# A change to a kernel

A Trainium2 kernel in Tile for eight cores. Each change is traced through the code before it is run; then its result is given, and at the end why.

## The inputs

From the reference program:

~~~python
D_MODEL = 1024
BATCH = 1
SEQ = 1024
DEPTH = 1
GRID_W = 64
CTX_LEN = 256
EPS = 1e-6
GDN_HEADS = 8
GDN_DK = 128
GDN_DV = 128
GDN_WIDTH = GDN_HEADS * GDN_DV
CONV_K = 5
CHUNK = 64
DIFF_HEADS = 8
DIFF_DQK = D_MODEL // DIFF_HEADS // 2
DIFF_DV = 2 * DIFF_DQK
DIFF_QK_WIDTH = 2 * DIFF_HEADS * DIFF_DQK
DIFF_V_WIDTH = DIFF_HEADS * DIFF_DV
Q_BLOCK = 128
ROPE_THETA = 10000.0
IN_SIZES = (3 * GDN_WIDTH, GDN_WIDTH, 2 * GDN_HEADS, 2 * GDN_HEADS,
            DIFF_QK_WIDTH, DIFF_QK_WIDTH, DIFF_V_WIDTH, DIFF_V_WIDTH, 2 * D_MODEL)
IN_COLS = 4 * GDN_WIDTH + 4 * GDN_HEADS + 2 * DIFF_QK_WIDTH + 2 * DIFF_V_WIDTH + 2 * D_MODEL
kernel_name = 'hybrid_gdn_diffattn_prefix_block'
_drawn_inputs = setup_float32
def setup_float32(seed: int = 0) -> dict:
    key = jax.random.key(0)
    ks = jax.random.split(key, 21)
    def nrm(k, shape, s):
        return jax.random.normal(k, shape, jnp.float32) * s
    dt = jnp.exp(jax.random.uniform(ks[8], (DEPTH, 2, GDN_HEADS), jnp.float32,
                                    minval=math.log(1e-3), maxval=math.log(1e-1)))
    return {
        'x': nrm(ks[0], (BATCH, SEQ, D_MODEL), 1.0),
        'c': nrm(ks[1], (BATCH, D_MODEL), 1.0),
        'ctx': nrm(ks[2], (BATCH, CTX_LEN, D_MODEL), 1.0),
        'c_ctx': nrm(ks[3], (D_MODEL,), 1.0),
        'w_ada': nrm(ks[4], (DEPTH, D_MODEL, 3 * D_MODEL), D_MODEL ** -0.5),
        'b_ada': nrm(ks[5], (DEPTH, 3 * D_MODEL), 0.01),
        'w_in': nrm(ks[6], (DEPTH, D_MODEL, IN_COLS), D_MODEL ** -0.5),
        'conv_w': nrm(ks[7], (DEPTH, CONV_K, 3 * GDN_WIDTH), CONV_K ** -0.5),
        'a_log': jnp.log(jax.random.uniform(ks[9], (DEPTH, 2, GDN_HEADS), jnp.float32, minval=1.0, maxval=16.0)),
        'dt_bias': dt + jnp.log(-jnp.expm1(-dt)),
        'gdn_norm_w': 1.0 + nrm(ks[10], (DEPTH, GDN_DV), 0.02),
        'q_norm_w': 1.0 + nrm(ks[11], (DEPTH, DIFF_DQK), 0.02),
        'k_norm_w': 1.0 + nrm(ks[12], (DEPTH, DIFF_DQK), 0.02),
        'lambda_q1': nrm(ks[13], (DEPTH, DIFF_DQK), 0.1),
        'lambda_k1': nrm(ks[14], (DEPTH, DIFF_DQK), 0.1),
        'lambda_q2': nrm(ks[15], (DEPTH, DIFF_DQK), 0.1),
        'lambda_k2': nrm(ks[16], (DEPTH, DIFF_DQK), 0.1),
        'diff_norm_w': 1.0 + nrm(ks[17], (DEPTH, DIFF_DV), 0.02),
        'w_oa': nrm(ks[18], (DEPTH, GDN_WIDTH, D_MODEL), GDN_WIDTH ** -0.5),
        'w_ob': nrm(ks[19], (DEPTH, DIFF_V_WIDTH, D_MODEL), DIFF_V_WIDTH ** -0.5),
        'w_out': nrm(ks[20], (DEPTH, D_MODEL, D_MODEL), D_MODEL ** -0.5),
    }
def setup_float32(seed=0):
    import zlib
    import numpy as np
    out = dict(_drawn_inputs(seed))
    spreads = {}
    factors = {'ctx': 2.907,
     'b_ada': 6.133,
     'gdn_norm_w': 8.0,
     'q_norm_w': 8.0,
     'k_norm_w': 8.0,
     'lambda_q1': 8.0,
     'lambda_k1': 8.0,
     'lambda_q2': 8.0,
     'lambda_k2': 8.0,
     'diff_norm_w': 8.0}
    for name, (base, spread) in spreads.items():
        noise = np.random.default_rng([zlib.crc32(name.encode()), seed]).standard_normal(out[name].shape)
        drawn = base * np.exp(spread * noise) if base else spread * noise
        out[name] = jnp.asarray(drawn.astype(out[name].dtype))
    for name, factor in factors.items():
        out[name] = (out[name] * factor).astype(out[name].dtype)
    return out
def setup_inputs():
    return {k: jnp.asarray(v).astype(jnp.bfloat16) for k, v in setup_float32(0).items()}
~~~

## The kernel

This version passes the check below. Parts that the changes do not touch are left out, as marked.

~~~python
import contextlib
import numpy as np
import ml_dtypes
import concourse.bass as bass
from concourse import mybir
F32 = mybir.dt.float32
F16 = mybir.dt.float16
BF = mybir.dt.bfloat16
AF = mybir.ActivationFunctionType
OP = mybir.AluOpType
AX = mybir.AxisListType
SMALL = (1, 2, 4, 8, 16)
GROUPS = ((0, 4), (4, 3), (7, 3))
def input_shard_spec():
    ax = ("core_a", "core_b", "hbm")
    return {"w_ada": (None, None, ax), "b_ada": (None, ax)}
def _consts():
    p = np.arange(128)
    eye = np.eye(128)
    uf = (p[:, None] <= p[None, :]).astype(np.float64)
    ca = np.concatenate([eye, uf, uf.T], 1).astype(np.float16)
    q = np.arange(32)
    def lvl(m):
        bi = q // m
        return ((bi[:, None] % 2 == 1) & (bi[None, :] == bi[:, None] - 1)).astype(np.float64)
    cols = []
    for m in SMALL:
        cols += [np.tile(-lvl(m), (4, 1)), np.tile(-lvl(m).T, (4, 1))]
    cols += [np.tile(np.eye(32), (4, 1))]
# ... lines 30 to 42 left out
def kernel(tc, ins, outs):
    nc = tc.nc
    out = outs[0]
    V, S, G, T, D = nc.vector, nc.scalar, nc.gpsimd, nc.tensor, nc.sync
    RG = [list(range(8))]
# ... lines 48 to 51 left out
    with es:
        cp = es.enter_context(tc.sbuf_pool(name="cp", bufs=1))
        wk = es.enter_context(tc.sbuf_pool(name="wk", bufs=2))
# ... lines 55 to 57 left out
        def ps(dt=F32):
            return pg.tile([128, 512 if dt == F32 else 1024], dt, name="g", tag="g")
        def eb():
            return pb.tile([128, 512], F32, name="s", tag="s")[:]
        def bc(a, n):
            return a.unsqueeze(len(a.shape)).broadcast_to(list(a.shape) + [n])
        def cpy(eng, out_, in_):
            if eng is S:
                S.activation(out=out_, in_=in_, func=AF.Copy)
            else:
                eng.tensor_copy(out=out_, in_=in_)
        win = ins["w_in"][0].rearrange("(k p) c -> p k c", p=128)
        cc = cp.tile([128, 8, 2], BF, name="cc")
        D.dma_start(out=cc[:, :, 0], in_=ins["c"][0].rearrange("(k p) -> p k", p=128))
        D.dma_start(out=cc[:, :, 1], in_=ins["c_ctx"][:].rearrange("(k p) -> p k", p=128))
        wada = cp.tile([128, 8, 384], BF, name="wada", tag="KU")
        D.dma_start(out=wada[:], in_=ins["w_ada"][0].rearrange("(k p) c -> p k c", p=128))
        bada = cp.tile([128, 3], BF, name="bada")
        D.dma_start(out=bada[:], in_=ins["b_ada"][0].rearrange("(j p) -> p j", p=128))
        ca = cp.tile([128, 384], F16, name="ca")
        G.dma_start(out=ca[:], in_=nc.inline_tensor(ca_np, name="cac")[:])
        x_sb = cp.tile([128, 10, 1024], BF, name="x_sb", tag="B")
        D.dma_start(out=x_sb[:, 0:2, :], in_=ins["ctx"][0].rearrange("(t p) d -> p t d", p=128))
        def load_x(t):
            return D.dma_start(out=x_sb[:, 2 + t:4 + t, :],
                               in_=ins["x"][0, t * 128:(t + 2) * 128, :].rearrange("(t p) d -> p t d", p=128))
# ... lines 84 to 86 left out
        U = (ca[:, 128:256], ca[:, 256:384])
        ones = cp.tile([128, 128], F16, name="ones")
        V.memset(ones[:], 1.0)
        onesb = cp.tile([128, 1], BF, name="onesb")
        V.memset(onesb[:], 1.0)
        qz = cp.tile([128, 2, 8, 128], F16, name="qz")
        V.memset(qz[64:128, 0], 0.0)
        V.memset(qz[0:64, 1], 0.0)
        kaug = cp.tile([128, 2, 1280], F16, name="kaug")
# ... lines 96 to 99 left out
        nmp = cp.tile([128, 2, 65], F16, name="nmp")
        V.memset(nmp[:], 0.0)
        kvb = cp.tile([128, 10, 258], F16, name="kvb")
        V.memset(kvb[:, :, 256:258], 1.0)
        mhalf = cp.tile([128, 40], F32, name="mhalf")
        V.memset(mhalf[:], -0.5)
        def powm(out_, in_, n):
            G.tensor_tensor(out=out_, in0=in_, in1=mhalf[:, 0:n], op=OP.pow)
        tcc = sm.tile([128, 16], F32, name="tcc")
        ccf = cc[:].rearrange("p k c -> p (k c)")
        S.activation(out=tcc[:], in_=ccf, func=AF.Tanh, scale=0.5)
        csil = cp.tile([128, 8, 2], F16, name="csil")
        V.scalar_tensor_tensor(out=csil[:].rearrange("p k c -> p (k c)"), in0=tcc[:], scalar=1.0, in1=ccf,
                               op0=OP.add, op1=OP.mult)
# ... lines 114 to 118 left out
        ada_m = cp.tile([128, 3, 2], F32, name="ada_m")
        V.scalar_tensor_tensor(out=ada_m[:], in0=pa[:, 0:6].rearrange("p (j c) -> p j c", c=2), scalar=0.5,
                               in1=bada[:].unsqueeze(2).broadcast_to([128, 3, 2]), op0=OP.mult, op1=OP.add)
        gate_t = cp.tile([128, 6], F32, name="gate_t")
        gi = V.tensor_copy(out=gate_t[:], in_=ada_m[:].rearrange("p j c -> p (j c)"))
        xd = load_x(4)
        tc.add_manual_dep(xd.ins, gi.ins.name, mybir.DependencyInfo(mybir.DependencyClass.Sync, mybir.DependencyReason.DATA),
                          reason="ada first")
        load_x(6)
        wall = cp.tile([128, 8, 1284], BF, name="wall", tag="W")
# ... lines 129 to 131 left out
        wgt = wall[:, :, 1024:1280]
        wab4 = wall[:, :, 1280:1284]
        def load_cols(dst, base):
            D.dma_start(out=dst, in_=win[:, :, bass.ds(pid * 128 + base, 128)])
        wab = cp.tile([128, 8, 4, 8], BF, name="wab")
        D.dma_start(out=wab[:], in_=win[:, :, 4096:4128].rearrange("p k (a h) -> p k a h", h=8))
        load_cols(wq[:, :, 1, :], 1024)
        cw = cp.tile([15, 128], BF, name="cw")
        D.dma_start(out=cw[:], in_=ins["conv_w"][0].rearrange("j (g c) -> (j g) c", g=3)[:, bass.ds(pid * 128, 128)])
        adt = cp.tile([128, 2, 2], BF, name="adt")
        D.dma_start(out=adt[:, 0, :], in_=ins["a_log"][0].rearrange("d h -> h d")[bass.ds(pid, 1), :][0].partition_broadcast(128))
        D.dma_start(out=adt[:, 1, :], in_=ins["dt_bias"][0].rearrange("d h -> h d")[bass.ds(pid, 1), :][0].partition_broadcast(128))
        cbf = cp.tile([128, 384], BF, name="cbf")
# ... lines 145 to 147 left out
        cb = cp.tile([128, 1376], F16, name="cb")
# ... lines 149 to 156 left out
        gains = cp.tile([128, 2, 64], BF, name="gains")
        D.dma_start(out=gains[:, 0, :], in_=ins["q_norm_w"][0].partition_broadcast(128))
        D.dma_start(out=gains[:, 1, :], in_=ins["k_norm_w"][0].partition_broadcast(128))
        lamv = cp.tile([128, 4, 64], BF, name="lamv")
        for i, n in enumerate(("lambda_q1", "lambda_k1", "lambda_q2", "lambda_k2")):
            D.dma_start(out=lamv[:, i, :], in_=ins[n][0].partition_broadcast(128))
        nrmw = cp.tile([128, 2], BF, name="nrmw")
        D.dma_start(out=nrmw[:, 0:1], in_=ins["gdn_norm_w"][0].unsqueeze(1))
        D.dma_start(out=nrmw[:, 1:2], in_=ins["diff_norm_w"][0].unsqueeze(1))
        x_mine = cp.tile([128, 1024], BF, name="x_mine")
# ... lines 167 to 169 left out
        cosT = cb[:, 352:864].rearrange("p (t e) -> p t e", t=8)
        sinT = cb[:, 864:1376].rearrange("p (t e) -> p t e", t=8)
        identb = cbf[:, 0:128]
        mneg = (cbf[:, 128:256], cbf[:, 256:384])
        ss = cp.tile([128, 10], F32, name="ss")
        rstd = cp.tile([128, 10], F32, name="rstd")
        dg = cp.tile([128, 10, 128], F16, name="dg", tag="dg")
        def stats(t0):
            for t in (t0, t0 + 1):
                junk = wk.tile([128, 1024], BF, name="junk", tag="w25")
                if t % 2 == 0:
                    S.activation(out=junk[:], in_=x_sb[:, t, :], func=AF.Square, accum_out=ss[:, t:t + 1])
                else:
                    V.scalar_tensor_tensor(out=junk[:], in0=x_sb[:, t, :], scalar=1.0, in1=x_sb[:, t, :],
                                           op0=OP.mult, op1=OP.mult, accum_out=ss[:, t:t + 1])
            sl = slice(t0, t0 + 2)
            V.tensor_scalar(out=ss[:, sl], in0=ss[:, sl], scalar1=1.0 / 1024, scalar2=1e-6, op0=OP.mult, op1=OP.add)
            powm(rstd[:, sl], ss[:, sl], 2)
        def diags(t0):
            for u in (t0, t0 + 1):
                V.tensor_scalar(out=dg[:, u, :], in0=ident, scalar1=rstd[:, u:u + 1], scalar2=None, op0=OP.mult)
        hT = cp.tile([128, 8, 1280], F16, name="hT", tag="E")
        ada = cp.tile([128, 8, 6], F32, name="ada")
        adav = ada[:].rearrange("p r (j c) -> p (r j) c", c=2)
        sc1 = cp.tile([128, 8, 2], F32, name="sc1")
        def hT_block(t0, nt):
            ci = 1 if t0 == 0 else 0
            for k in range(8):
# ... lines 198 to 209 left out
        ET = mybir.EngineType
# ... lines 211 to 230 left out
        cbuf = cp.tile([128, 3 * 1288 + 1920], F16, name="cbuf", tag="C")
# ... lines 232 to 234 left out
        cwT = cp.tile([128, 15], F32, name="cwT")
        adf = cp.tile([128, 2, 2], F32, name="adf")
# ... lines 237 to 246 left out
        ab = cp.tile([128, 10, 4], F32, name="ab")
        V.tensor_copy(out=ab[:].rearrange("p t a -> p (t a)"), in_=pab[:, 0:40])
# ... lines 249 to 252 left out
        sil = cp.tile([128, 3, 1280], F16, name="sil", tag="H")
        blocks = ((0, 256, 2), (256, 512, 262), (768, 512, 774))
        def proj(g):
            for bi, (b0, n, r0) in enumerate(blocks):
                if g == 0 and b0 == 0:
                    continue
                pp = eb()
                for k in range(8):
                    T.matmul(pp[:, 0:n], lhsT=wq[:, k, g, :], rhs=hT[:, k, b0:b0 + n], start=(k == 0), stop=(k == 7))
                cpy(S if bi % 2 else V, raw[:, g, r0:r0 + n], pp[:, 0:n])
        def conv(g):
            for (b0, n, r0) in blocks:
# ... lines 265 to 270 left out
                th = wk.tile([128, 512], F16, name="th")
# ... lines 272 to 275 left out
        nat = cp.tile([128, 3, 10, 128], F16, name="nat")
        def natural(g, eng):
            for (c0, n) in ((0, 5), (5, 5)) if g else ((2, 4), (6, 4)):
                pt = ps(F16)
                for i in range(n):
                    T.transpose(pt[:, i * 128:(i + 1) * 128], sil[:, g, (c0 + i) * 128:(c0 + i + 1) * 128], ident)
                cpy(eng, nat[:, g, c0:c0 + n, :], pt[:, 0:n * 128].rearrange("p (c e) -> p c e", e=128))
        proj(1)
        negA = cp.tile([128, 2], F32, name="negA")
        S.activation(out=negA[:], in_=adf[:, 0, :], func=AF.Exp)
        V.tensor_scalar(out=negA[:], in0=negA[:], scalar1=-1.0, scalar2=None, op0=OP.mult)
        xa = cp.tile([128, 10, 2], F32, name="xa")
        V.tensor_tensor(out=xa[:], in0=ab[:, :, 0:2], in1=adf[:, 1, :].unsqueeze(1).broadcast_to([128, 10, 2]), op=OP.add)
        xab = cp.tile([128, 10, 2], F32, name="xab")
        V.scalar_tensor_tensor(out=xab[:], in0=xa[:], scalar=-1.0, in1=xa[:], op0=OP.mult, op1=OP.max)
        S.activation(out=xab[:], in_=xab[:], func=AF.Exp, scale=-1.0)
        S.activation(out=xab[:], in_=xab[:], func=AF.Ln, bias=1.0)
        V.scalar_tensor_tensor(out=xa[:], in0=xa[:], scalar=0.0, in1=xab[:], op0=OP.max, op1=OP.add)
        V.tensor_tensor(out=xa[:], in0=xa[:], in1=negA[:].unsqueeze(1).broadcast_to([128, 10, 2]), op=OP.mult)
        gh = cp.tile([128, 10, 2], F16, name="gh")
        V.tensor_scalar(out=gh[:], in0=xa[:], scalar1=-60000.0, scalar2=None, op0=OP.max)
        beta = cp.tile([128, 10, 2], F32, name="beta")
        S.activation(out=beta[:], in_=ab[:, :, 2:4], func=AF.Tanh, scale=0.5)
        V.tensor_scalar(out=beta[:], in0=beta[:], scalar1=0.5, scalar2=0.5, op0=OP.mult, op1=OP.add)
# ... lines 300 to 303 left out
        ngc = cp.tile([128, 10, 2], F32, name="ngc")
        gcv = pc[:, 0:20].rearrange("p (d c) -> p c d", d=2)
        V.tensor_scalar(out=ngc[:], in0=gcv, scalar1=-1.0, scalar2=None, op0=OP.mult)
        ekd = cp.tile([128, 10, 2], F32, name="ekd")
        V.tensor_tensor(out=ekd[:], in0=pc[:, 20:40].rearrange("p (c d) -> p c d", d=2), in1=ngc[:], op=OP.add)
        egl = cp.tile([128, 10, 2], F32, name="egl")
        S.activation(out=egl[:], in_=pc[:, 20:40].rearrange("p (c d) -> p c d", d=2), func=AF.Exp)
        egc = cp.tile([128, 10, 2], F32, name="egc")
        S.activation(out=egc[:], in_=ngc[:], func=AF.Exp, scale=-1.0)
        S.activation(out=ekd[:], in_=ekd[:], func=AF.Exp)
        kbs = cp.tile([128, 10, 2], F32, name="kbs")
        V.tensor_scalar(out=kbs[:], in0=egc[:], scalar1=-2.0, scalar2=None, op0=OP.mult)
        k_i = conv(1)
        DT = cp.tile([128, 10, 2, 128], F16, name="DT", tag="DT")
# ... lines 318 to 331 left out
        DTb = cp.tile([128, 10, 2, 128], F16, name="DTb", tag="DTb")
# ... lines 333 to 335 left out
        ssk = cp.tile([128, 2, 10], F32, name="ssk")
        rk = cp.tile([128, 10], F32, name="rk")
        rq = cp.tile([128, 10], F32, name="rq")
        def norms(g):
            c0 = 0 if g else 2
            sq = wk.tile([128, 1280], BF, name="sq", tag="w25")
            for (b0, n, r0) in blocks:
                if g or b0:
                    V.tensor_tensor(out=sq[:, b0:b0 + n], in0=sil[:, g, b0:b0 + n], in1=sil[:, g, b0:b0 + n], op=OP.mult)
            pn = ps()
            for c in range(c0, 10):
                T.matmul(pn[:, c:c + 1], lhsT=sq[:, c * 128:(c + 1) * 128], rhs=onesb[:], start=True, stop=True)
            V.tensor_scalar(out=ssk[:, g, c0:], in0=pn[:, c0:10], scalar1=4e-6, scalar2=1.0 if g else 128.0, op0=OP.add, op1=OP.mult)
        norms(1)
        rk2 = cp.tile([128, 10], F32, name="rk2")
        vsc = cp.tile([128, 10], F32, name="vsc")
        V.reciprocal(out=rk2[:], in_=ssk[:, 1, :])
        XPA = cp.tile([128, 4, 10, 2, 128], F16, name="XPA", tag="B")
# ... lines 354 to 360 left out
        KU = cp.tile([128, 10, 2, 512], F16, name="KU", tag="KU")
        kdq, uw = KU[:, :, :, 0:256], KU[:, :, :, 256:512]
        vk = cp.tile([128, 10, 3, 128], F16, name="vk", tag="I")
        gs = wk.tile([128, 10, 128], F16, name="gs", tag="w25")
# ... lines 365 to 376 left out
        with tc.issue_after(at_i.ins):
            V.tensor_tensor(out=vsc[:], in0=rk[:], in1=ssk[:, 1, :], op=OP.mult)
            suw = cp.tile([128, 10, 2], F32, name="suw")
# ... lines 380 to 387 left out
        Xc = cp.tile([128, 10, 2, 32], F16, name="Xc")
        XTc = cp.tile([128, 10, 2, 32], F16, name="XTc")
        Pc = cp.tile([128, 10, 2, 32], F16, name="Pc")
        P32 = cp.tile([128, 10, 128], F16, name="P32", tag="P32")
        P64 = cp.tile([128, 10, 128], F16, name="P64", tag="P64")
        quad = (V, S, V, S)
        def q4(b):
            return slice(b * 32, b * 32 + 32)
        def fl(a):
            return a.rearrange("p c d i -> p (c d i)")
        def inv_begin(c0, n):
            sl = slice(c0, c0 + n)
            for b in range(4):
                cpy(quad[b], A32[q4(b), sl, :, q4(b)], AT[q4(b), sl, :, q4(b)])
            pp = ps()
            pv = pp[:, 0:n * 64].rearrange("p (c d i) -> p c d i", d=2, i=32)
            for i in range(n):
                for d in range(2):
                    T.matmul(pv[:, i, d, :], lhsT=A32[:, c0 + i, d, :], rhs=I32s, start=True, stop=True)
            V.tensor_tensor(out=Pc[:, sl], in0=pv, in1=mk[:, 0].unsqueeze(1).broadcast_to([128, n, 2, 32]), op=OP.mult)
            V.tensor_tensor(out=Xc[:, sl].rearrange("p c d i -> p (c d) i"), in0=Pc[:, sl].rearrange("p c d i -> p (c d) i"),
                            in1=I32s.unsqueeze(1).broadcast_to([128, 2 * n, 32]), op=OP.add)
        def inv_expand(c0, n):
            sl = slice(c0, c0 + n)
            V.transpose(out=fl(XTc[:, sl]), in_=fl(Xc[:, sl]))
            for b in range(4):
                cpy(quad[b], XB[q4(b), sl, :, q4(b)], XTc[q4(b), sl])
# ... lines 415 to 430 left out
        def blk2(a, o):
            return a.rearrange("p (b two e) -> p two b e", two=2, e=32)[:, o]
# ... lines 433 to 480 left out
        def inv_level(li):
            for (c0, n) in GROUPS:
                inv_expand(c0, n)
                inv_small(c0, n, li)
# ... lines 485 to 497 left out
        qs = wk.tile([128, 8, 128], F16, name="qs", tag="w25")
        qe = cp.tile([128, 8, 2, 128], F16, name="qe")
# ... lines 500 to 502 left out
        for cg in range(1, 5):
# ... lines 504 to 511 left out
            sl = slice(cg * 2, cg * 2 + 2)
            G.tensor_tensor(out=kdq[:, sl, :, 128:256], in0=qs[:, cg * 2 - 2:cg * 2].unsqueeze(2).broadcast_to([128, 2, 2, 128]),
                            in1=DT[:, sl], op=OP.mult)
        inv_level(3)
# ... lines 516 to 521 left out
        qb = cp.tile([128, 8, 128], F16, name="qb", tag="qb")
        for t in range(10):
            n = 256 if t < 2 else 384
            pp = eb()
            for k in range(8):
                T.matmul(pp[:, 0:n], lhsT=hT[:, k, t * 128:(t + 1) * 128], rhs=wt[:, k, 0:n], start=(k == 0), stop=(k == 7))
            S.activation(out=kvb[:, t, 0:256], in_=pp[:, 0:256], func=AF.Copy)
            if t >= 2:
                V.tensor_copy(out=qb[:, t - 2, :], in_=pp[:, 256:384])
        fr = cp.tile([128, 10, 2, 256], F16, name="fr", tag="C")
        nw = cp.tile([128, 2], F32, name="nw")
        V.tensor_scalar(out=nw[:, 0:1], in0=nrmw[:, 0:1], scalar1=0.5, scalar2=None, op0=OP.mult)
        V.tensor_scalar(out=nw[:, 1:2], in0=nrmw[:, 1:2], scalar1=0.5 * 0.8, scalar2=None, op0=OP.mult)
        zs = cp.tile([128, 8, 256], F16, name="zs", tag="DTb")
        def zproj(t):
            pp = eb()
            for k in range(8):
                T.matmul(pp[:, 0:256], lhsT=hT[:, k, (t + 2) * 128:(t + 3) * 128], rhs=wz[:, k, :], start=(k == 0), stop=(k == 7))
            th = wk.tile([128, 256], F16, name="thz")
            S.activation(out=th[:], in_=pp[:, 0:256], func=AF.Tanh, scale=0.5)
            V.scalar_tensor_tensor(out=zs[:, t, :], in0=th[:], scalar=1.0, in1=pp[:, 0:256], op0=OP.add, op1=OP.mult)
        for ci_, c in enumerate((0, 1, 2, 9, 3, 8, 4, 7, 5, 6)):
            if ci_ < 8:
                zproj(ci_)
            pp = eb()
            for d in range(2):
                T.matmul(pp[:, d * 256:(d + 1) * 256].rearrange("p (a e) -> p a e", a=2), lhsT=XB[:, c, d, :],
                         rhs=vk[:, c, 0:2 + d:1 + d, :], start=True, stop=True)
                if d:
                    S.activation(out=uw[:, c, d, :], in_=pp[:, d * 256:(d + 1) * 256], func=AF.Copy, scale=suw[:, c, d:d + 1])
                else:
                    V.tensor_scalar(out=uw[:, c, d, :], in0=pp[:, d * 256:(d + 1) * 256], scalar1=suw[:, c, d:d + 1], scalar2=None, op0=OP.mult)
            p2 = ps()
            w_ = 256 if c >= 2 else 128
            for d in range(2):
                T.matmul(p2[:, d * 256:d * 256 + w_], lhsT=uw[:, c, d, 128:256], rhs=kdq[:, c, d, 0:w_], start=True, stop=(c < 2), skip_group_check=True)
                if c >= 2:
                    T.matmul(p2[:, d * 256 + 128:d * 256 + 256], lhsT=qe[:, c - 2, d, :], rhs=ident, start=False, stop=True, skip_group_check=True)
            for d in range(2):
                if c != (0, 1)[d] and c != (9, 2)[d]:
                    V.scalar_tensor_tensor(out=fr[:, c, d, 0:128], in0=ident, scalar=egl[:, c, d:d + 1], in1=p2[:, d * 256:d * 256 + 128],
                                           op0=OP.mult, op1=OP.add)
            if c >= 2:
                S.activation(out=fr[:, c, :, 128:256], in_=p2[:].rearrange("p (d e) -> p d e", d=2)[:, :, 128:256], func=AF.Copy)
        gf = cp.tile([128, 2, 64], F16, name="gf")
        V.tensor_copy(out=gf[:], in_=gains[:])
        tabs = cp.tile([128, 2, 2, 8, 64], F16, name="tabs", tag="tabs")
        for a in range(2):
            gb = gf[:, a, :].unsqueeze(1).broadcast_to([128, 8, 64])
            G.tensor_tensor(out=tabs[:, a, 0], in0=cosT, in1=gb, op=OP.mult)
            gv = gf[:, a, :].rearrange("p (r h f) -> p r h f", r=2, h=2)
            sv = sinT.rearrange("p t (r h f) -> p t r h f", r=2, h=2)
            tv = tabs[:, a, 1].rearrange("p t (r h f) -> p t r h f", r=2, h=2)
            for r in range(2):
                for h in range(2):
                    G.tensor_tensor(out=tv[:, :, r, h, :], in0=sv[:, :, r, h, :],
                                    in1=gv[:, r, 1 - h, :].unsqueeze(1).broadcast_to([128, 8, 16]), op=OP.mult)
        lam = cp.tile([128, 2], F32, name="lam")
        lj = cp.tile([128, 2, 64], F32, name="lj")
        for i in range(2):
            V.tensor_tensor(out=lj[:, i, :], in0=lamv[:, 2 * i, :], in1=lamv[:, 2 * i + 1, :], op=OP.mult)
        V.tensor_reduce(out=lam[:], in_=lj[:], axis=AX.X, op=OP.add)
        S.activation(out=lam[:], in_=lam[:], func=AF.Exp)
        nlam = cp.tile([128, 1], F32, name="nlam")
        V.scalar_tensor_tensor(out=nlam[:], in0=lam[:, 1:2], scalar=-0.2, in1=lam[:, 0:1], op0=OP.add, op1=OP.subtract)
        cl = cp.tile([128, 2], F32, name="cl")
        V.scalar_tensor_tensor(out=cl[:, 0:1], in0=nlam[:], scalar=-1.0, in1=nlam[:], op0=OP.mult, op1=OP.max)
        V.tensor_scalar(out=cl[:, 0:1], in0=cl[:, 0:1], scalar1=1.0, scalar2=None, op0=OP.max)
        V.reciprocal(out=cl[:, 0:1], in_=cl[:, 0:1])
        V.tensor_tensor(out=cl[:, 1:2], in0=cl[:, 0:1], in1=nlam[:], op=OP.mult)
        epsb = cp.tile([128, 1], F32, name="epsb")
        V.scalar_tensor_tensor(out=epsb[:], in0=cl[:, 0:1], scalar=1e-6, in1=cl[:, 0:1], op0=OP.mult, op1=OP.mult)
        qkss = cp.tile([128, 18, 2], F32, name="qkss")
        for a in (1, 0):
            src = qb[:] if a == 0 else kvb[:, :, 0:128]
            nt = 8 if a == 0 else 10
            o_ = 0 if a == 0 else 8
            sq = wk.tile([128, 10, 128], BF, name="sq", tag="w25")
            V.tensor_tensor(out=sq[:, 0:nt, :], in0=src, in1=src, op=OP.mult)
            V.tensor_reduce(out=qkss[:, o_:o_ + nt, :], in_=sq[:, 0:nt, :].rearrange("p t (c e) -> p t c e", c=2), axis=AX.X, op=OP.add)
        V.tensor_scalar(out=qkss[:, 0:8], in0=qkss[:, 0:8], scalar1=64e-6, scalar2=None, op0=OP.add)
        V.tensor_scalar(out=qkss[:, 8:18], in0=qkss[:, 8:18], scalar1=1.0 / 64, scalar2=1e-6, op0=OP.mult, op1=OP.add)
        rqk = cp.tile([128, 18, 2], F32, name="rqk")
        S.activation(out=rqk[:], in_=qkss[:], func=AF.Ln)
        S.activation(out=rqk[:], in_=rqk[:], func=AF.Exp, scale=-0.5)
        rot = cp.tile([128, 18, 128], F16, name="rot", tag="rot")
        for a in (1, 0):
            E = G if a else V
            src = qb[:] if a == 0 else kvb[:, 2:10, 0:128]
            o_ = 0 if a == 0 else 10
            t1 = wk.tile([128, 8, 128], F16, name="t1", tag="w25")
            for c in range(2):
                cs = slice(c * 64, c * 64 + 64)
                E.tensor_tensor(out=rot[:, o_:o_ + 8, cs], in0=src[:, :, cs], in1=tabs[:, a, 0], op=OP.mult)
                sv = src[:, :, cs].rearrange("p t (r h f) -> p t r h f", r=2, h=2)
                tv = tabs[:, a, 1].rearrange("p t (r h f) -> p t r h f", r=2, h=2)
                ov = t1[:, :, cs].rearrange("p t (r h f) -> p t r h f", r=2, h=2)
                for h in range(2):
                    for r in range(2):
                        E.tensor_tensor(out=ov[:, :, r, h, :], in0=sv[:, :, r, 1 - h, :], in1=tv[:, :, r, h, :], op=OP.mult)
            E.tensor_tensor(out=rot[:, o_:o_ + 8, :], in0=rot[:, o_:o_ + 8, :], in1=t1[:], op=OP.add)
        for c in range(2):
            cs = slice(c * 64, c * 64 + 64)
            G.tensor_tensor(out=rot[:, 8:10, cs], in0=kvb[:, 0:2, cs], in1=gf[:, 1, :].unsqueeze(1).broadcast_to([128, 2, 64]), op=OP.mult)
        for t0 in (8, 14, 0):
            n = {8: 6, 14: 4, 0: 8}[t0]
            rv = rot[:, t0:t0 + n, :].rearrange("p t (c e) -> p t c e", c=2)
            (G if t0 else V).tensor_tensor(out=rv, in0=rv, in1=bc(rqk[:, t0:t0 + n, :], 64), op=OP.mult)
            pt = ps(F16)
            for i in range(n):
                T.transpose(pt[:, i * 128:(i + 1) * 128], rot[:, t0 + i, :], ident)
            pv = pt[:, 0:n * 128].rearrange("p (t e) -> p t e", e=128)
            if t0:
                cpy(S, kaug[0:64, 0, (t0 - 8) * 128:(t0 - 8 + n) * 128], pt[0:64, 0:n * 128])
                cpy(V, kaug[64:128, 1, (t0 - 8) * 128:(t0 - 8 + n) * 128], pt[64:128, 0:n * 128])
            else:
                cpy(S, qz[0:64, 0], pv[0:64])
                cpy(V, qz[64:128, 1], pv[64:128])
        def finish1(po, n, scl, eps):
            s_ = sm.tile([128, 4], F32, name="s_")
            jk = wk.tile([128, 128], F16, name="jk")
# ... lines 643 to 649 left out
            r_ = sm.tile([128, 4], F32, name="r_")
# ... lines 651 to 654 left out
        def finish2(r_, po, n, zcol, t0, send):
            y = wk.tile([128, 4, 128], F16, name="y")
            for i in range(n):
                V.scalar_tensor_tensor(out=y[:, i, :], in0=po[:, i * 128:(i + 1) * 128], scalar=r_[:, i:i + 1],
                                       in1=zs[:, t0 + i, zcol:zcol + 128], op0=OP.mult, op1=OP.mult)
            pt = ps(F16)
            for i in range(n):
                T.transpose(pt[:, i * 128:(i + 1) * 128], y[:, i, :], ident)
            w1 = nw[:, (1 if zcol else 0):(2 if zcol else 1)]
            V.tensor_scalar(out=send[:, t0:t0 + n, :], in0=pt[:, 0:n * 128].rearrange("p (t e) -> p t e", e=128), scalar1=w1,
                            scalar2=None, op0=OP.mult)
        srB = cp.tile([128, 2, 8, 128], F16, name="srB", tag="rot")
        sendB, recvB = srB[:, 0], srB[:, 1]
        po2 = [None]
        def banks(ts, tp):
            if ts is not None:
                nm3 = sm.tile([128, 2, 3], F32, name="nm3")
            if tp is not None:
                pT = wk.tile([128, 2, 10, 128], F16, name="pT")
            for b in range(5):
                if ts is not None:
                    sp = eb()
                    if b == 2:
                        for c in range(2):
                            T.matmul(sp[:, (1 - c) * 256:(2 - c) * 256], lhsT=qz[:, c, ts, :], rhs=kaug[:, c, 1024:1280], start=True, stop=True)
                        V.tensor_reduce(out=nm3[:, :, 2], in_=sp.rearrange("p (c k) -> p c k", c=2), axis=AX.X, op=OP.max, negate=True)
                    else:
                        c, h = divmod(b if b < 2 else b - 1, 2)
                        T.matmul(sp, lhsT=qz[:, c, ts, :], rhs=kaug[:, c, h * 512:(h + 1) * 512], start=True, stop=True)
                        V.tensor_reduce(out=nm3[:, 1 - c, h:h + 1], in_=sp, axis=AX.X, op=OP.max, negate=True)
                if tp is not None:
                    sp = eb()
                    for i in range(4):
                        c, kt = divmod(b * 4 + i, 10)
                        T.matmul(sp[:, i * 128:(i + 1) * 128], lhsT=kaug[:, c, kt * 128:(kt + 1) * 128], rhs=qz[:, c, tp, :], start=True, stop=True)
                    S.activation(out=pT[:].rearrange("p c t e -> p (c t e)")[:, b * 512:(b + 1) * 512], in_=sp, func=AF.Exp)
            if ts is not None:
                V.tensor_reduce(out=nmp[:, ts % 2, 0:65:64], in_=nm3[:], axis=AX.X, op=OP.min)
                pr = ps()
                T.matmul(pr[0:65, 0:128], lhsT=nmp[:, ts % 2, :], rhs=ident, start=True, stop=True)
                cpy(S, qz[64:65, 0, ts, :], pr[64:65, 0:128])
                cpy(S, qz[0:1, 1, ts, :], pr[0:1, 0:128])
            return pT if tp is not None else None
        ob = [None]
        def mix(t, pT):
            po = ps()
            for c in range(2):
                for kt in range(10):
                    T.matmul(po[:, c * 129:c * 129 + 129], lhsT=pT[:, c, kt, :], rhs=kvb[:, kt, 128:257], start=(kt == 0), stop=(kt == 9))
            il = sm.tile([128, 2], F32, name="il")
            V.reciprocal(out=il[:], in_=po[:, 128:258:129])
            V.tensor_tensor(out=il[:], in0=il[:], in1=cl[:], op=OP.mult)
            o1 = wk.tile([128, 128], F32, name="o1")
            S.activation(out=o1[:], in_=po[:, 129:257], func=AF.Copy, scale=il[:, 1:2])
            if t % 2 == 0:
                ob[0] = wk.tile([128, 2, 128], F32, name="ob")
            V.scalar_tensor_tensor(out=ob[0][:, t % 2, :], in0=po[:, 0:128], scalar=il[:, 0:1], in1=o1[:], op0=OP.mult, op1=OP.add)
            if t % 2:
                ov = ob[0][:].rearrange("p a e -> p (a e)")
                return finish1(ov, 2, None, epsb[:]), ov, 2, 128, t - 1, sendB
            return None
        mA = cp.tile([128, 8, 128], F16, name="mA", tag="qb")
        mBT = cp.tile([128, 2, 8, 128], F16, name="mBT", tag="GS")
        mB, mT = mBT[:, 0], mBT[:, 1]
        def branch(a, rv, w_, dst, h):
            hs = slice(h * 4, h * 4 + 4)
            pp = ps()
            for i in range(4):
                for s in range(8):
                    T.matmul(pp[:, i * 128:(i + 1) * 128], lhsT=w_[:, s, (h * 4 + i) * 128:(h * 4 + i + 1) * 128], rhs=rv[:, s, :],
                             start=(s == 0), stop=(s == 7))
            V.scalar_tensor_tensor(out=dst[:, hs, :], in0=recvG[:, hs, a, :], scalar=1.0,
                                   in1=pp[:].rearrange("p (t e) -> p t e", e=128), op0=OP.add, op1=OP.mult)
        banks(0, None)
        banks(1, None)
        gsend = cp.tile([128, 8, 2, 128], F16, name="gsend", tag="GS")
        def gate_piece(q):
            a, b = divmod(q, 2)
            pp = eb()
            for k in range(8):
                T.matmul(pp[:], lhsT=wgt[:, k, a * 128:(a + 1) * 128], rhs=hT[:, k, 256 + b * 512:768 + b * 512],
                         start=(k == 0), stop=(k == 7))
            S.activation(out=gsend[:, b * 4:(b + 1) * 4, a, :], in_=pp.rearrange("p (t e) -> p t e", e=128), func=AF.Tanh, scale=0.5)
        pts = {}
        st = cp.tile([128, 10, 2, 128], F16, name="st", tag="H")
        orders = ((0, 1, 2, 3, 4, 5, 6, 7, 8, 9), (1, 0, 9, 8, 7, 6, 5, 4, 3, 2))
        for i in range(9):
            for d in range(2):
                c, cn = orders[d][i], orders[d][i + 1]
                pp = ps()
                T.matmul(pp[:, 0:128], lhsT=kdq[:, c, d, 0:128], rhs=uw[:, c, d, 0:128], start=True, stop=(i == 0))
                if i:
                    T.matmul(pp[:, 0:128], lhsT=fr[:, c, d, 0:128], rhs=st[:, c, d, :], start=False, stop=True)
                cpy(S if d else V, st[:, cn, d, :], pp[:, 0:128])
            if i in (0, 4, 8):
                gate_piece(i // 4)
# ... lines 751 to 755 left out
        gate_piece(3)
        recvG = cp.tile([128, 8, 2, 128], F16, name="recvG")
        with tc.collective(replica_groups=RG, shared_outs=[recvG[:]], sems=1) as co:
            (rs,) = co.sems
            inc = co.remote_dma_broadcast_einops(recvG[:].rearrange("p r a e -> p r (a e)"), gsend[:].rearrange("p r a e -> p r (a e)"),
                                                 remote_sem=rs, rearrange="R P S F -> S P R F")
            co.wait_inc(rs, inc, acquire=[recvG[:]])
        woa = cp.tile([128, 8, 1024], BF, name="woa", tag="B")
        D.dma_start(out=woa[:], in_=ins["w_oa"][0].rearrange("(k p) c -> p k c", p=128))
        wob = cp.tile([128, 8, 1024], BF, name="wob", tag="W")
        D.dma_start(out=wob[:], in_=ins["w_ob"][0].rearrange("(k p) c -> p k c", p=128))
        wout = cp.tile([128, 8, 1024], BF, name="wout", tag="E")
        D.dma_start(out=wout[:], in_=ins["w_out"][0].rearrange("(k p) c -> p k c", p=128))
        gate_b = cp.tile([128, 1024], F16, name="gate_b", tag="tabs")
        adg = cp.tile([128, 8], F16, name="adg")
        V.tensor_copy(out=adg[:], in_=adav[:, 16:24, 0])
# ... lines 772 to 777 left out
        sendA = cp.tile([128, 8, 128], F16, name="sendA", tag="dg")
        oa = cp.tile([128, 8, 128], F32, name="oa", tag="I")
# ... lines 780 to 792 left out
        def gdn_send():
            for t0 in (0, 4):
                finish2(ra[t0], oa[:, t0:t0 + 4].rearrange("p a e -> p (a e)"), 4, 0, t0, sendA)
            recvA = cp.tile([128, 8, 128], F16, name="recvA", tag="P32")
            with tc.collective(replica_groups=RG, shared_outs=[recvA[:]], sems=1) as co:
                (rs,) = co.sems
                inc = co.remote_dma_broadcast_einops(recvA[:], sendA[:], remote_sem=rs, rearrange="R P S F -> S P R F")
                co.wait_inc(rs, inc, acquire=[recvA[:]])
            return recvA
# ... lines 802 to 824 left out
        fin = cp.tile([128, 1024], BF, name="fin", tag="P64")
        fall = cp.tile([128, 2, 8, 512], BF, name="fall", tag="KU")
        for h in range(2):
# ... lines 828 to 831 left out
            f1 = wk.tile([128, 512], F32, name="f1", tag="w25")
# ... lines 833 to 844 left out
~~~

## The check

Each version is built for the chip and then run in the instruction-level simulator with its race detector on. The run must end, and the outputs must be finite and agree with the reference within bounds. A version can fail by a data race, a semaphore race, a deadlock, NaN or inf, wrong values, a read of memory that it has not written, or a refusal by the build. The simulator fills memory that was never written with NaN and refuses most reads of bytes that still belong to an earlier tile. Tile gives a tile its slot at its first write; tiles of one tag take their slots in the order in which the code first writes them, while other ready work may be reordered; a deadlock over slots is found when the kernel is built.

## Change 1, to the kernel above

~~~diff
--- before.py
+++ after.py
@@ -528,6 +528,77 @@
             S.activation(out=kvb[:, t, 0:256], in_=pp[:, 0:256], func=AF.Copy)
             if t >= 2:
                 V.tensor_copy(out=qb[:, t - 2, :], in_=pp[:, 256:384])
+        def prep_a():
+            gf = cp.tile([128, 2, 64], F16, name="gf")
+            V.tensor_copy(out=gf[:], in_=gains[:])
+            tabs = cp.tile([128, 2, 2, 8, 64], F16, name="tabs", tag="tabs")
+            for a in range(2):
+                gb = gf[:, a, :].unsqueeze(1).broadcast_to([128, 8, 64])
+                G.tensor_tensor(out=tabs[:, a, 0], in0=cosT, in1=gb, op=OP.mult)
+                gv = gf[:, a, :].rearrange("p (r h f) -> p r h f", r=2, h=2)
+                sv = sinT.rearrange("p t (r h f) -> p t r h f", r=2, h=2)
+                tv = tabs[:, a, 1].rearrange("p t (r h f) -> p t r h f", r=2, h=2)
+                for r in range(2):
+                    for h in range(2):
+                        G.tensor_tensor(out=tv[:, :, r, h, :], in0=sv[:, :, r, h, :],
+                                        in1=gv[:, r, 1 - h, :].unsqueeze(1).broadcast_to([128, 8, 16]), op=OP.mult)
+            lam = cp.tile([128, 2], F32, name="lam")
+            lj = cp.tile([128, 2, 64], F32, name="lj")
+            for i in range(2):
+                V.tensor_tensor(out=lj[:, i, :], in0=lamv[:, 2 * i, :], in1=lamv[:, 2 * i + 1, :], op=OP.mult)
+            V.tensor_reduce(out=lam[:], in_=lj[:], axis=AX.X, op=OP.add)
+            S.activation(out=lam[:], in_=lam[:], func=AF.Exp)
+            nlam = cp.tile([128, 1], F32, name="nlam")
+            V.scalar_tensor_tensor(out=nlam[:], in0=lam[:, 1:2], scalar=-0.2, in1=lam[:, 0:1], op0=OP.add, op1=OP.subtract)
+            cl = cp.tile([128, 2], F32, name="cl")
+            V.scalar_tensor_tensor(out=cl[:, 0:1], in0=nlam[:], scalar=-1.0, in1=nlam[:], op0=OP.mult, op1=OP.max)
+            V.tensor_scalar(out=cl[:, 0:1], in0=cl[:, 0:1], scalar1=1.0, scalar2=None, op0=OP.max)
+            V.reciprocal(out=cl[:, 0:1], in_=cl[:, 0:1])
+            V.tensor_tensor(out=cl[:, 1:2], in0=cl[:, 0:1], in1=nlam[:], op=OP.mult)
+            epsb = cp.tile([128, 1], F32, name="epsb")
+            V.scalar_tensor_tensor(out=epsb[:], in0=cl[:, 0:1], scalar=1e-6, in1=cl[:, 0:1], op0=OP.mult, op1=OP.mult)
+            qkss = cp.tile([128, 18, 2], F32, name="qkss")
+            for a in (1, 0):
+                src = qb[:] if a == 0 else kvb[:, :, 0:128]
+                nt = 8 if a == 0 else 10
+                o_ = 0 if a == 0 else 8
+                sq = wk.tile([128, 10, 128], BF, name="sq", tag="w25")
+                V.tensor_tensor(out=sq[:, 0:nt, :], in0=src, in1=src, op=OP.mult)
+                V.tensor_reduce(out=qkss[:, o_:o_ + nt, :], in_=sq[:, 0:nt, :].rearrange("p t (c e) -> p t c e", c=2), axis=AX.X, op=OP.add)
+            V.tensor_scalar(out=qkss[:, 0:8], in0=qkss[:, 0:8], scalar1=64e-6, scalar2=None, op0=OP.add)
+            V.tensor_scalar(out=qkss[:, 8:18], in0=qkss[:, 8:18], scalar1=1.0 / 64, scalar2=1e-6, op0=OP.mult, op1=OP.add)
+            rqk = cp.tile([128, 18, 2], F32, name="rqk")
+            for sl_ in (slice(8, 18), slice(0, 8)):
+                n_ = 2 * (sl_.stop - sl_.start)
+                powm(rqk[:, sl_].rearrange("p t c -> p (t c)"), qkss[:, sl_].rearrange("p t c -> p (t c)"), n_)
+            rot = cp.tile([128, 18, 128], F16, name="rot", tag="rot")
+            for a in (1, 0):
+                E = G if a else V
+                src = qb[:] if a == 0 else kvb[:, 2:10, 0:128]
+                o_ = 0 if a == 0 else 10
+                t1 = wk.tile([128, 8, 128], F16, name="t1", tag="w25")
+                for c in range(2):
+                    cs = slice(c * 64, c * 64 + 64)
+                    E.tensor_tensor(out=rot[:, o_:o_ + 8, cs], in0=src[:, :, cs], in1=tabs[:, a, 0], op=OP.mult)
+                    sv = src[:, :, cs].rearrange("p t (r h f) -> p t r h f", r=2, h=2)
+                    tv = tabs[:, a, 1].rearrange("p t (r h f) -> p t r h f", r=2, h=2)
+                    ov = t1[:, :, cs].rearrange("p t (r h f) -> p t r h f", r=2, h=2)
+                    for h in range(2):
+                        for r in range(2):
+                            E.tensor_tensor(out=ov[:, :, r, h, :], in0=sv[:, :, r, 1 - h, :], in1=tv[:, :, r, h, :], op=OP.mult)
+                E.tensor_tensor(out=rot[:, o_:o_ + 8, :], in0=rot[:, o_:o_ + 8, :], in1=t1[:], op=OP.add)
+            for c in range(2):
+                cs = slice(c * 64, c * 64 + 64)
+                G.tensor_tensor(out=rot[:, 8:10, cs], in0=kvb[:, 0:2, cs], in1=gf[:, 1, :].unsqueeze(1).broadcast_to([128, 2, 64]), op=OP.mult)
+            return tabs, cl, epsb, rqk, rot
+        gsend = cp.tile([128, 8, 2, 128], F16, name="gsend", tag="GS")
+        def gate_piece(q):
+            a, b = divmod(q, 2)
+            pp = eb()
+            for k in range(8):
+                T.matmul(pp[:], lhsT=wgt[:, k, a * 128:(a + 1) * 128], rhs=hT[:, k, 256 + b * 512:768 + b * 512],
+                         start=(k == 0), stop=(k == 7))
+            S.activation(out=gsend[:, b * 4:(b + 1) * 4, a, :], in_=pp.rearrange("p (t e) -> p t e", e=128), func=AF.Tanh, scale=0.5)
         fr = cp.tile([128, 10, 2, 256], F16, name="fr", tag="C")
         nw = cp.tile([128, 2], F32, name="nw")
         V.tensor_scalar(out=nw[:, 0:1], in0=nrmw[:, 0:1], scalar1=0.5, scalar2=None, op0=OP.mult)
@@ -543,6 +614,10 @@
         for ci_, c in enumerate((0, 1, 2, 9, 3, 8, 4, 7, 5, 6)):
             if ci_ < 8:
                 zproj(ci_)
+            else:
+                gate_piece(ci_ - 8)
+            if ci_ == 4:
+                tabs, cl, epsb, rqk, rot = prep_a()
             pp = eb()
             for d in range(2):
                 T.matmul(pp[:, d * 256:(d + 1) * 256].rearrange("p (a e) -> p a e", a=2), lhsT=XB[:, c, d, :],
@@ -550,7 +625,7 @@
                 if d:
                     S.activation(out=uw[:, c, d, :], in_=pp[:, d * 256:(d + 1) * 256], func=AF.Copy, scale=suw[:, c, d:d + 1])
                 else:
-                    V.tensor_scalar(out=uw[:, c, d, :], in0=pp[:, d * 256:(d + 1) * 256], scalar1=suw[:, c, d:d + 1], scalar2=None, op0=OP.mult)
+                    S.activation(out=uw[:, c, d, :], in_=pp[:, d * 256:(d + 1) * 256], func=AF.Copy, scale=suw[:, c, d:d + 1])
             p2 = ps()
             w_ = 256 if c >= 2 else 128
             for d in range(2):
@@ -563,66 +638,8 @@
                                            op0=OP.mult, op1=OP.add)
             if c >= 2:
                 S.activation(out=fr[:, c, :, 128:256], in_=p2[:].rearrange("p (d e) -> p d e", d=2)[:, :, 128:256], func=AF.Copy)
-        gf = cp.tile([128, 2, 64], F16, name="gf")
-        V.tensor_copy(out=gf[:], in_=gains[:])
-        tabs = cp.tile([128, 2, 2, 8, 64], F16, name="tabs", tag="tabs")
-        for a in range(2):
-            gb = gf[:, a, :].unsqueeze(1).broadcast_to([128, 8, 64])
-            G.tensor_tensor(out=tabs[:, a, 0], in0=cosT, in1=gb, op=OP.mult)
-            gv = gf[:, a, :].rearrange("p (r h f) -> p r h f", r=2, h=2)
-            sv = sinT.rearrange("p t (r h f) -> p t r h f", r=2, h=2)
-            tv = tabs[:, a, 1].rearrange("p t (r h f) -> p t r h f", r=2, h=2)
-            for r in range(2):
-                for h in range(2):
-                    G.tensor_tensor(out=tv[:, :, r, h, :], in0=sv[:, :, r, h, :],
-                                    in1=gv[:, r, 1 - h, :].unsqueeze(1).broadcast_to([128, 8, 16]), op=OP.mult)
-        lam = cp.tile([128, 2], F32, name="lam")
-        lj = cp.tile([128, 2, 64], F32, name="lj")
-        for i in range(2):
-            V.tensor_tensor(out=lj[:, i, :], in0=lamv[:, 2 * i, :], in1=lamv[:, 2 * i + 1, :], op=OP.mult)
-        V.tensor_reduce(out=lam[:], in_=lj[:], axis=AX.X, op=OP.add)
-        S.activation(out=lam[:], in_=lam[:], func=AF.Exp)
-        nlam = cp.tile([128, 1], F32, name="nlam")
-        V.scalar_tensor_tensor(out=nlam[:], in0=lam[:, 1:2], scalar=-0.2, in1=lam[:, 0:1], op0=OP.add, op1=OP.subtract)
-        cl = cp.tile([128, 2], F32, name="cl")
-        V.scalar_tensor_tensor(out=cl[:, 0:1], in0=nlam[:], scalar=-1.0, in1=nlam[:], op0=OP.mult, op1=OP.max)
-        V.tensor_scalar(out=cl[:, 0:1], in0=cl[:, 0:1], scalar1=1.0, scalar2=None, op0=OP.max)
-        V.reciprocal(out=cl[:, 0:1], in_=cl[:, 0:1])
-        V.tensor_tensor(out=cl[:, 1:2], in0=cl[:, 0:1], in1=nlam[:], op=OP.mult)
-        epsb = cp.tile([128, 1], F32, name="epsb")
-        V.scalar_tensor_tensor(out=epsb[:], in0=cl[:, 0:1], scalar=1e-6, in1=cl[:, 0:1], op0=OP.mult, op1=OP.mult)
-        qkss = cp.tile([128, 18, 2], F32, name="qkss")
-        for a in (1, 0):
-            src = qb[:] if a == 0 else kvb[:, :, 0:128]
-            nt = 8 if a == 0 else 10
-            o_ = 0 if a == 0 else 8
-            sq = wk.tile([128, 10, 128], BF, name="sq", tag="w25")
-            V.tensor_tensor(out=sq[:, 0:nt, :], in0=src, in1=src, op=OP.mult)
-            V.tensor_reduce(out=qkss[:, o_:o_ + nt, :], in_=sq[:, 0:nt, :].rearrange("p t (c e) -> p t c e", c=2), axis=AX.X, op=OP.add)
-        V.tensor_scalar(out=qkss[:, 0:8], in0=qkss[:, 0:8], scalar1=64e-6, scalar2=None, op0=OP.add)
-        V.tensor_scalar(out=qkss[:, 8:18], in0=qkss[:, 8:18], scalar1=1.0 / 64, scalar2=1e-6, op0=OP.mult, op1=OP.add)
-        rqk = cp.tile([128, 18, 2], F32, name="rqk")
-        S.activation(out=rqk[:], in_=qkss[:], func=AF.Ln)
-        S.activation(out=rqk[:], in_=rqk[:], func=AF.Exp, scale=-0.5)
-        rot = cp.tile([128, 18, 128], F16, name="rot", tag="rot")
-        for a in (1, 0):
-            E = G if a else V
-            src = qb[:] if a == 0 else kvb[:, 2:10, 0:128]
-            o_ = 0 if a == 0 else 10
-            t1 = wk.tile([128, 8, 128], F16, name="t1", tag="w25")
-            for c in range(2):
-                cs = slice(c * 64, c * 64 + 64)
-                E.tensor_tensor(out=rot[:, o_:o_ + 8, cs], in0=src[:, :, cs], in1=tabs[:, a, 0], op=OP.mult)
-                sv = src[:, :, cs].rearrange("p t (r h f) -> p t r h f", r=2, h=2)
-                tv = tabs[:, a, 1].rearrange("p t (r h f) -> p t r h f", r=2, h=2)
-                ov = t1[:, :, cs].rearrange("p t (r h f) -> p t r h f", r=2, h=2)
-                for h in range(2):
-                    for r in range(2):
-                        E.tensor_tensor(out=ov[:, :, r, h, :], in0=sv[:, :, r, 1 - h, :], in1=tv[:, :, r, h, :], op=OP.mult)
-            E.tensor_tensor(out=rot[:, o_:o_ + 8, :], in0=rot[:, o_:o_ + 8, :], in1=t1[:], op=OP.add)
-        for c in range(2):
-            cs = slice(c * 64, c * 64 + 64)
-            G.tensor_tensor(out=rot[:, 8:10, cs], in0=kvb[:, 0:2, cs], in1=gf[:, 1, :].unsqueeze(1).broadcast_to([128, 2, 64]), op=OP.mult)
+        gate_piece(2)
+        gate_piece(3)
         for t0 in (8, 14, 0):
             n = {8: 6, 14: 4, 0: 8}[t0]
             rv = rot[:, t0:t0 + n, :].rearrange("p t (c e) -> p t c e", c=2)
@@ -673,15 +690,20 @@
                 pT = wk.tile([128, 2, 10, 128], F16, name="pT")
             for b in range(5):
                 if ts is not None:
-                    sp = eb()
-                    if b == 2:
+                    if b == 4:
+                        sp = eb()
                         for c in range(2):
-                            T.matmul(sp[:, (1 - c) * 256:(2 - c) * 256], lhsT=qz[:, c, ts, :], rhs=kaug[:, c, 1024:1280], start=True, stop=True)
+                            h_ = slice(c * 64, c * 64 + 64)
+                            T.matmul(sp[:, (1 - c) * 256:(2 - c) * 256], lhsT=qz[h_, c, ts, :], rhs=kaug[h_, c, 1024:1280], start=True, stop=True)
                         V.tensor_reduce(out=nm3[:, :, 2], in_=sp.rearrange("p (c k) -> p c k", c=2), axis=AX.X, op=OP.max, negate=True)
-                    else:
-                        c, h = divmod(b if b < 2 else b - 1, 2)
-                        T.matmul(sp, lhsT=qz[:, c, ts, :], rhs=kaug[:, c, h * 512:(h + 1) * 512], start=True, stop=True)
-                        V.tensor_reduce(out=nm3[:, 1 - c, h:h + 1], in_=sp, axis=AX.X, op=OP.max, negate=True)
+                    elif b % 2 == 0:
+                        h = b // 2
+                        sps = (eb(), eb())
+                        for c in range(2):
+                            h_ = slice(c * 64, c * 64 + 64)
+                            T.matmul(sps[c], lhsT=qz[h_, c, ts, :], rhs=kaug[h_, c, h * 512:(h + 1) * 512], start=True, stop=True)
+                        for c in range(2):
+                            V.tensor_reduce(out=nm3[:, 1 - c, h:h + 1], in_=sps[c], axis=AX.X, op=OP.max, negate=True)
                 if tp is not None:
                     sp = eb()
                     for i in range(4):
@@ -727,14 +749,6 @@
                                    in1=pp[:].rearrange("p (t e) -> p t e", e=128), op0=OP.add, op1=OP.mult)
         banks(0, None)
         banks(1, None)
-        gsend = cp.tile([128, 8, 2, 128], F16, name="gsend", tag="GS")
-        def gate_piece(q):
-            a, b = divmod(q, 2)
-            pp = eb()
-            for k in range(8):
-                T.matmul(pp[:], lhsT=wgt[:, k, a * 128:(a + 1) * 128], rhs=hT[:, k, 256 + b * 512:768 + b * 512],
-                         start=(k == 0), stop=(k == 7))
-            S.activation(out=gsend[:, b * 4:(b + 1) * 4, a, :], in_=pp.rearrange("p (t e) -> p t e", e=128), func=AF.Tanh, scale=0.5)
         pts = {}
         st = cp.tile([128, 10, 2, 128], F16, name="st", tag="H")
         orders = ((0, 1, 2, 3, 4, 5, 6, 7, 8, 9), (1, 0, 9, 8, 7, 6, 5, 4, 3, 2))
@@ -746,14 +760,11 @@
                 if i:
                     T.matmul(pp[:, 0:128], lhsT=fr[:, c, d, 0:128], rhs=st[:, c, d, :], start=False, stop=True)
                 cpy(S if d else V, st[:, cn, d, :], pp[:, 0:128])
-            if i in (0, 4, 8):
-                gate_piece(i // 4)
             if i == 2:
                 pts[0] = banks(2, 0)
             if i == 6:
                 pts[1] = banks(3, 1)
                 mix(0, pts.pop(0))
-        gate_piece(3)
         recvG = cp.tile([128, 8, 2, 128], F16, name="recvG")
         with tc.collective(replica_groups=RG, shared_outs=[recvG[:]], sems=1) as co:
             (rs,) = co.sems
~~~

### Trace

1. The hunks in order.
 - Hunk 1 adds `prep_a()`, which holds the moved rotary, lambda and norm code. It replaces Ln/Exp by `powm` on `qkss` slices. It touches tags `tabs`, `rot` and `w25`. The hunk also moves `gsend` (tag `GS`) and `gate_piece` up.
 - Hunk 2 calls `gate_piece(ci_ - 8)` at `ci_` 8 and 9, and `prep_a()` at `ci_ == 4`.
 - Hunk 3 moves the d=0 write of `uw` from V to S.
 - Hunk 4 deletes the old block and adds `gate_piece(2)` and `gate_piece(3)`.
 - Hunk 5 changes the score pass of `banks`: K falls from 128 to 64 by halves. Two `eb()` tiles serve b = 0 and b = 2, and one serves b = 4.
 - Hunks 6 and 7 delete the old `gsend`, `gate_piece` and their calls.

2. Do the operands of `prep_a` exist at `ci_ == 4`? `qb` and `kvb[:, t, 0:256]` are written for all t in the loop before `fr`. `gains`, `lamv`, `cosT` and `sinT` come from loads far above. The `return tabs, cl, epsb, rqk, rot` binds the names that the later printed code reads: `bc(rqk...)`, `rot`, `cl` in `mix`, and `epsb[:]` in `finish1`. `gf` stays local, and its reads are inside `prep_a`. Every name resolves in the printed lines.

3. Is `powm` in bounds and legal? `slice(8, 18)` gives n_ = 20 and `slice(0, 8)` gives 16, while `mhalf` has 40 columns. The 18x2 fp32 slices are contiguous, so "p t c -> p (t c)" is a flat run. `qkss`, `rqk` and `mhalf` are all `cp` tiles in SBUF, so GpSimd touches no PSUM. Both slices together cover all 18 rows. The result is x^-0.5, as exp(-0.5 ln x) was. Both `tensor_scalar` lines write `qkss` before it is read, and the epsilon keeps it positive. This closes.

4. Can `w25` (in `wk`, bufs 2) lock? Inside `prep_a` its tiles are two `sq`, then two `t1`. Each `sq` ends at its `tensor_reduce`. Each `t1` ends at its add into `rot`. The earlier holder `qs` is read by the printed `kdq` writes in the `cg` loop, which stand before `prep_a`. None of these reads needs a tile that is first written later, so no cycle appears.

5. Tags `tabs`, `rot` and `GS`: `tabs` is followed by `gate_b`, `rot` by `srB`, and `gsend` by `mBT`. Those successors are still written later in the code. The last readers stay ahead of them: the `E.tensor_tensor` lines for `tabs`, the transposes for `rot`, and the gate broadcast for `gsend`. The relative order is unchanged, and no printed tile stands before `gsend` in `GS`.

6. Are all pieces of `gsend` written before the broadcast? `ci_ = 8` gives q = 0 (a=0, b=0), and `ci_ = 9` gives q = 1 (a=0, b=1). The two calls after the loop give q = 2 (a=1, b=0) and q = 3 (a=1, b=1). Together they write t 0:8 for both a. `wgt` lies in `wall` (tag `W`) and `hT` in tag `E`. Their successors `wob` and `wout` come after the collective. Nothing is left unwritten.

7. The `uw` write on S: ScalarE may read PSUM and write SBUF, and `suw[:, c, d:d+1]` is a [128,1] scale, as d=1 already uses. The values are the same. The `p2` matmuls read `uw` through tracked accesses, so the engine change is covered.

8. `banks`, the score values. Does halving K lose a term? `qz[64:128, 0]` and `qz[0:64, 1]` were set to 0.0. The data copies fill only `qz[0:64, 0]` and `qz[64:128, 1]`. Rows 64 of c=0 and 0 of c=1 are written at the end of `banks(ts)`, after that ts has been scored. The dropped rows therefore contributed zero times `kaug`. `h_` is 0:64 for c=0 and 64:128 for c=1, on both operands. The scores are equal, and the later tp pass still uses all 128 rows, the max row included.

9. Coverage of `nm3`: b=0 writes h=0 for both c, b=2 writes h=1 for both c, and b=4 writes column 2. b=1 and b=3 do nothing for ts. All 6 columns are written before the min reduce. At b=0 and b=2 two `eb()` tiles are live at once. The buffer count of `pb` is among the left-out lines. Whether it gives both a slot at once cannot be settled here.

10. Where do the new matmuls sit in the PE array? K = 64 at start partition 0 takes the upper two row groups, and K = 64 at start partition 64 takes the lower two. These are two different row tiles of one tiling mode, with M = 128 reaching all four PSUM quadrants. The Trainium skill's page on TensorE says that matmuls in distinct row groups run concurrently, starting about 4 ns apart. FIFO start and end order does not keep their PSUM writes apart in time.

11. b = 0: `sps = (eb(), eb())` gives c=0 one tile and c=1 another. Each tile is [128, 512] fp32, which is 2048 bytes, a whole bank. Both are unreleased until their reductions, so they are different banks. The two row tiles write different banks. b = 2 has the same form and closes the same way.

12. b = 4: `sp = eb()` is taken once. Then `T.matmul(sp[:, (1 - c) * 256:(2 - c) * 256], lhsT=qz[h_, c, ts, :], ...)` runs twice:
 - c = 0: rows 0:64, columns 256:512, bytes 1024 to 2047 of the bank.
 - c = 1: rows 64:128, columns 0:256, bytes 0 to 1023 of the same bank.
 Are disjoint columns enough? The Trainium skill's page on PSUM states that different row tiles may not access one bank at the same time, and that software must synchronise them. It reports error 1004 when two TensorE writes from different row tiles hit one bank and quadrant, at 4 or more fp32 columns per matmul. Here each has 256 columns over all four quadrants.

13. Does anything order the pair? They are neighbours on the PE queue, with no instruction of the loop body between them. The first reader is the V `tensor_reduce` after both. Tile gives two TensorE instructions in one tensor queue order only, and row tiles are the stated exception where that is not enough. No semaphore stands between them. In the old code both matmuls had K = 128, so they used the same full array and could not overlap as separate row tiles.

14. Does the second `start=True` harm the first? It clears written bits over the bank, not data. Neither matmul accumulates, so the values would survive. The fault is the unordered shared bank, not the flags.

15. How soon is it met? `banks(0, None)` runs on every core after the `qz` and `kaug` copies, with ts = 0, tp = None. Its b = 4 trip issues the pair back to back. `banks(1, None)` and the later calls with a ts repeat it.

16. Weighing. Steps 2 to 9 and 14 show no wrong value and no read of unwritten bytes. The only open point is the hidden buffer count in step 9. The b = 4 pair of step 12 stands on every schedule: two row tiles, one bank, nothing between them. The forecast is a PSUM bank conflict, reported as a race at the first `banks` call.

Verdict before the run: it fails with a data race (chance of passing: 9 in 100).

### Result

The version failed with a data race.

~~~text
concourse.bass_interp.WorkerRaceCondition: Worker process crashed during simulation: 1 (exit code 1), 2 (exit code 1), 3 (exit code 1), 4 (exit code 1), 5 (exit code 1), 6 (exit code 1), 7 (exit code 1), 8 (exit code 1)
Worker 1 raised bass_rust.PsumBankConflict: PSUM bank conflict (core 0): PE WRITE(s_1896) and the earlier PE WRITE(s_1896) both use PSUM bank 4, partitions 0-31, and nothing orders them: the earlier instruction is PE instruction #1866 and engine PE is only synchronized with PE instructions through #1856. PSUM collision: two Tensor Engine matmuls from different row tiles (stationary operands at SBUF partitions 0 and 64, tiling mode 64x128) write the same PSUM bank quadrant (partitions 0-127 and 0-127) without ordering. The PE array runs different row tiles of one tiling mode concurrently; on tr [cut]
Prior Instruction I-1897 :  PE Matmult out=[dt.float32@s_1896_set+256:[[512, 128], [1, 256]]] in=[dt.float16@kaug_133_set+1024:[[2560, 64], [1, 256]], dt.float16@qz_130_set:[[2048, 64], [1, 128]]] start_tensor_calc=True stop_tensor_calc=True tile_size=(64, 128) tile_position=(0, 0) ldweights=False  layer=timed_kernel
Current Instruction I-1898 :  PE Matmult out=[dt.float32@s_1896_set:[[512, 128], [1, 256]]] in=[dt.float16@kaug_133_set+166144:[[2560, 64], [1, 256]], dt.float16@qz_130_set+132096:[[2048, 64], [1, 128]]] start_tensor_calc=True stop_tensor_calc=True tile_size=(64, 128) tile_position=(64, 0) ldweights=False  update:S[PE_88]+=2 layer=timed_kernel
Prior Instruction Traceback:
File "kernel.py", line 750, in kernel
banks(0, None)
File "kernel.py", line 697, in banks
T.matmul(sp[:, (1 - c) * 256:(2 - c) * 256], lhsT=qz[h_, c, ts, :], rhs=kaug[h_, c, 1024:1280], start=True, stop=True)
~~~

## Trying a fix

Steps 12 and 13 found it: PE Matmults I-1897 at tile_position (0, 0) and I-1898 at (64, 0) both write s_1896, bank 4, unordered. Separate eb() tiles at b == 4 cure it and keep K = 64.

~~~diff
--- before.py
+++ after.py
@@ -692,9 +692,10 @@
                 if ts is not None:
                     if b == 4:
-                        sp = eb()
+                        sps = (eb(), eb())
                         for c in range(2):
                             h_ = slice(c * 64, c * 64 + 64)
-                            T.matmul(sp[:, (1 - c) * 256:(2 - c) * 256], lhsT=qz[h_, c, ts, :], rhs=kaug[h_, c, 1024:1280], start=True, stop=True)
-                        V.tensor_reduce(out=nm3[:, :, 2], in_=sp.rearrange("p (c k) -> p c k", c=2), axis=AX.X, op=OP.max, negate=True)
+                            T.matmul(sps[c][:, 0:256], lhsT=qz[h_, c, ts, :], rhs=kaug[h_, c, 1024:1280], start=True, stop=True)
+                        for c in range(2):
+                            V.tensor_reduce(out=nm3[:, 1 - c, 2:3], in_=sps[c][:, 0:256], axis=AX.X, op=OP.max, negate=True)
                     elif b % 2 == 0:
                         h = b // 2
~~~

Each row tile now writes its own bank, and reuse of a bank waits for the reduction that read it. The two reductions fill both entries of column 2 of nm3 from the 256 columns written. Two live s tiles are no more than b = 0 already takes, and the build accepted that, so no slot deadlock is likely. The remaining risk is a later fault that the early stop hid, such as numerical error or a race past the first banks call. Chance of passing: 88 in 100.

The patched version passed the check.

The pass confirms that separate tiles for the b == 4 pair remove the conflict and that the outputs stay within bounds; it was not run on a chip. The patch cures the fault: each row tile has its own bank and K stays 64. It gives up the single shared tile and single reduction, taking a second `eb()` tile and a second `tensor_reduce`. No other printed pair needs mending.

## Why change 1 failed

The rule is the one on the Trainium skill's PSUM page: different row tiles may not access one bank at the same time, and software must order them. Before the change both matmuls spanned K = 128, one full-array tile, so queue order was enough.

A chip would be harmed: the page measures error 1004 for such pairs at 4 or more fp32 columns, here 256. This kernel on a chip: not run.

The trace in hindsight. Step 12 decided it, with step 13 on ordering; step 15 named the first call, `banks(0, None)`, rightly. The message lists all eight workers as crashed, but prints the conflict for worker 1 (core 0) alone. Step 9 left the buffer count of `pb` open because the lines are left out; the patched version takes `sps = (eb(), eb())` at b = 0, 2 and 4 and passes, so the count suffices. Step 11 also holds: the pairs at b = 0 and b = 2 stand unchanged in the patched version. Its pass likewise bears out steps 2 to 8 on the moved code, `powm`, the `uw` engine change and the halved K, as far as the check goes; no run tested those hunks alone.

To carry over. When matmuls use different row tiles of one tiling mode of the PE array, as when K = 128 is narrowed to partition halves starting at 0 and 64, check that those not ordered by a wait or an explicit drain write different PSUM banks or quadrants; disjoint columns of one tile and queue order under Tile are not enough.
